# Transformer block: adaptive norms, latent and sliding-window attention, squared-ReLU MLP

A Trainium2 kernel in raw Bass for eight cores, and a series of changes to it. Each change is traced through the code, then its result is given.

`build_program` records one transformer block for 2048 tokens, in `NG = 4` groups of 512, as lists of operations for five queues. `S.op` and `S.dma` store a lambda together with the buffers that it reads and writes; `S.emit` turns the lists into instructions only at the end, when each lambda is called with its engine handle. The read and write lists, kept per `Buf`, are what order the engines. All SBUF tiles are slices of one arena, and most uses of the eight PSUM banks take them in rotation from `Rot`. After attention and the output projection, four MLP passes of `mlp_up` and `mlp_down` update `X1T` in place, and `final` scales each group by its root-mean-square factor in `RX2` and stores it.

## The inputs

The reference program's inputs, by name, type and shape, before any split over the cores:

~~~text
x: float32 [8, 2048, 1024]
c: float32 [8, 1024]
w_ada: float32 [1, 1024, 6144]
b_ada: float32 [1, 6144]
norm_mix_g: float32 [1, 1024]
w_in: float32 [1, 1024, 1440]
g_qa: float32 [1, 384]
w_qb: float32 [1, 384, 8, 96]
g_kva: float32 [1, 256]
w_kvb: float32 [1, 256, 8, 128]
sinks: float32 [1, 8]
w_o: float32 [1, 1024, 1024]
norm_mlp_g: float32 [1, 1024]
w_up: float32 [1, 1024, 4096]
w_down: float32 [1, 4096, 1024]
final_g: float32 [1024]
~~~

## The kernel

This version passes the check below. Parts that the changes do not touch are left out, as marked.

~~~python
import numpy as np
import concourse.bass as bass
import concourse.mybir as mybir
from concourse.bass_utils import run_bass_kernel_spmd
from contextlib import ExitStack
F32 = mybir.dt.float32
BF16 = mybir.dt.bfloat16
ALU = mybir.AluOpType
AF = mybir.ActivationFunctionType
T = 2048
D = 1024
NT = 16
KC = 8
NG = 4
EPS = 1e-6
NEG = -1.0e6
PH_ALL = "sa012x3yce"
def _sz(dt):
    return 2 if dt == BF16 else 4
class Alloc:
    def __init__(self, name, lo, hi, phases):
        self.name, self.lo, self.hi, self.phases = name, lo, hi, phases
        self.bufs = []
        self.overl = []
class Buf:
    __slots__ = ("name", "alloc", "w", "r", "dsem", "dcnt")
    def __init__(self, name, alloc=None):
        self.name, self.alloc = name, alloc
        self.w = None
# ... lines 30 to 44 left out
class Sched:
    ENGS = ["pe", "act", "dve", "pool", "sp"]
    def __init__(self):
        self.ops = {e: [] for e in self.ENGS}
        self.final = []
# ... lines 50 to 74 left out
    def op(self, eng, fn, r=(), w=()):
        o = Op(eng, fn)
        self._collect(o, r, w)
        self.ops[eng].append(o)
        return o
    def dma(self, q, fn, key, r=(), w=()):
        o = Op(q, fn)
        o.dma = True
        o.dbuf = key
        self._collect(o, r, w)
        key.dcnt += 16
        o.dval = key.dcnt
        self.ops[q].append(o)
        return o
    def emit(self, nc, es, block, handles):
        sem_budget = [0]
        def newsem(name):
            sem_budget[0] += 1
            return es.enter_context(nc.semaphore(name))
# ... lines 94 to 145 left out
        def _(h):
            run("pe", h)
        @block.scalar
        def _(h):
            run("act", h)
        @block.vector
        def _(h):
            run("dve", h)
        @block.gpsimd
        def _(h):
            run("pool", h)
        @block.sync
        def _(h):
            run("sp", h)
class Arena:
    def __init__(self, nbytes, plan):
        self.nbytes, self.plan = nbytes, plan
        self.allocs = []
        self.t = None
    def alloc(self, name, nbytes, phases):
        nbytes = (nbytes + 63) // 64 * 64
        lo = self.plan[name] if self.plan is not None else 0
# ... lines 168 to 223 left out
SBUF_BYTES = 207 * 1024
def build_program(plan=None):
    nc = bass.Bass("TRN2", target_bir_lowering=False)
    S = Sched()
    AR = Arena(SBUF_BYTES, plan)
    def din(name, shape, dt=F32):
        return nc.dram_tensor(name, list(shape), dt, kind="ExternalInput").ap()
# ... lines 231 to 244 left out
    out_d = nc.dram_tensor("out", [NG * 128, KC * 512], F32, kind="ExternalOutput").ap()
    es = ExitStack()
    with es:
        AR.t = es.enter_context(nc.sbuf_tensor("arena", [128, AR.nbytes // 2], BF16))
        PS = es.enter_context(nc.psum_tensor("ps", [128, 8, 512], F32))
        bankb = [Buf(f"bank{i}") for i in range(8)]
        def bk(i, rows=None, cols=None):
            r0, r1 = rows if rows else (0, 128)
            c0, c1 = cols if cols else (0, 512)
            return PS[r0:r1, i, c0:c1]
# ... lines 255 to 260 left out
        def tile1(name, shape, dtype, phases):
            a, v = region(name, shape, dtype, phases)
            return v, Buf(name, a)
# ... lines 264 to 269 left out
        CCOL, BADA, GQKV, SINK = COLS[:, 0:8], COLS[:, 8:56], COLS[:, 80:85], COLS[:, 88:96]
        GCOLS = COLS[:, 56:80].rearrange("p (a b) -> p a b", a=3, b=8)
# ... lines 272 to 359 left out
        NQ = 10
# ... lines 361 to 382 left out
        NSQ = 6
# ... lines 384 to 399 left out
        TK = [LATF[:, i, :] for i in range(2)]
# ... lines 401 to 421 left out
        PSTR = AR.nbytes // 2
        arena_handle = AR.t
        def rap(off, dims, parts=128):
            return bass.AP(tensor=arena_handle, offset=off, ap=[[PSTR, parts]] + [list(d) for d in dims])
        def v_tile_out(t):
            return rap(V_E0[t // 4] + (t % 4) * 768, [[192, 4], [128, 2], [1, 64]])
        def vaug(t, h):
            return rap(V_E0[t // 4] + (t % 4) * 768 + (h // 2) * 192 + (0 if h % 2 == 0 else 64), [[1, 128]])
        def swv_tile_out(t):
            return rap(SWV_E0 + t * 192, [[128, 2], [1, 64]])
        def swvaug(t, kv):
            return rap(SWV_E0 + t * 192 + (0 if kv == 0 else 64), [[1, 128]])
        def bcast_row(d_ap, n):
            return bass.AP(tensor=d_ap.tensor, offset=d_ap.offset, ap=[[0, 128], [1, n]])
        def mm(bank, rows, cols, lhsT, rhs, start, stop, r):
            S.op("pe", lambda h: h.matmul(bk(bank, rows, cols), lhsT=lhsT, rhs=rhs, start=start, stop=stop),
                 r=r, w=[bankb[bank]])
        def rstd_rows(bank, dst, bdst, nf):
            S.op("act", lambda h: h.activation(out=dst, in_=bk(bank), func=AF.Ln, scale=1.0 / nf, bias=EPSC),
                 r=[bankb[bank], bEPS], w=[bdst])
            S.op("act", lambda h: h.activation(out=dst, in_=dst, func=AF.Exp, scale=-0.5), r=[bdst], w=[bdst])
# ... lines 443 to 447 left out
        def ada_dma(n2, slot):
            S.dma("pool", lambda h: h.dma_start(out=WAD[slot].rearrange("p a b -> p (a b)"),
                                                in_=wada_d[n2 * 128:(n2 + 1) * 128, :]), bWAD[slot], w=[bWAD[slot]])
        def ada_items(n2, slot, bank, nxt=None):
            items = []
            for half in range(2):
                def go(half=half):
                    for k in range(8):
                        mm(bank, None, (half, half + 1), WAD[slot][:, k, half * 128:(half + 1) * 128], SILU[:, k:k + 1],
# ... lines 457 to 473 left out
        def x_square(k):
            S.op("act", lambda h: h.activation(out=SQX[k], in_=XT[:, k, :], func=AF.Square),
                 r=[bXD[k // 4], bXT[k]], w=[bSQX[k]])
        def x_sum(k, bank):
            mm(bank, None, None, ONESB, SQX[k], k == 0, k == 7, [bONES, bSQX[k]])
            if k == 7:
                rstd_rows(bank, RX, bRX, D)
        def x_scale(k, i=1):
            S.op("dve", lambda h: h.scalar_tensor_tensor(out=HTG[i][:, k, :], in0=XT[:, k, :], scalar=GC1[:, k:k + 1],
                                                         in1=RX, op0=ALU.mult, op1=ALU.mult),
                 r=[bXD[k // 4], bXT[k], bRX, bGC1], w=[bHTG[i][k]])
        class Rot:
            def __init__(self, banks):
                self.banks, self.i = banks, 0
            def next(self):
                b = self.banks[self.i % len(self.banks)]
                self.i += 1
                return b
# ... lines 492 to 508 left out
        def proj(rot, blk, after, G):
            HT, bHT = HTG[min(G, 1)], bHTG[min(G, 1)]
            return group(rot, None, None, [(WIN[blk][:, k, :], HT[:, k, :], [bWIN[blk], bHT[k]]) for k in range(8)], after)
        def it(fs, cost=1.0, tag=None):
            return [(cost, f, tag if i == len(fs) - 1 else None) for i, f in enumerate(fs)]
        def swa_streams(G, rot):
            def plus(eng, out, in_, m, r, w):
                if eng == "act":
                    S.op("act", lambda h: h.activation(out=out, in_=in_, func=AF.Identity, bias=BCOL[:, m:m + 1]), r=r + [bBCOL], w=w)
                else:
                    S.op("dve", lambda h: h.tensor_scalar(out=out, in0=in_, scalar1=BCOL[:, m:m + 1], scalar2=None, op0=ALU.add),
                         r=r + [bBCOL], w=w)
            def swk_after(b):
                plus("act" if G == 0 else "dve", SWK[:, G * 512:(G + 1) * 512], bk(b), 5, [bankb[b]], [bSWK[G]])
            def swq_after(c4):
                def f(b):
                    plus("act" if c4 % 2 == 0 or G == 0 else "dve", SWQ[:, :, c4, :],
                         bk(b).rearrange("p (a b) -> p a b", a=4, b=128), 6 + c4, [bankb[b]], [bSWQ[c4]])
                return f
            def swv_after(t):
                def f(b):
                    S.op("dve", lambda h: h.tensor_tensor(
                        out=swv_tile_out(t), in0=bk(b, None, (0, 128)).rearrange("p (a b) -> p a b", a=2, b=64),
                        in1=BIASV.rearrange("p (a b) -> p a b", a=2, b=64), op=ALU.add), r=[bankb[b], bBIASV], w=[bSWV[t]])
                return f
            HT, bHT = HTG[min(G, 1)], bHTG[min(G, 1)]
            k_ = it(proj(rot, 5, swk_after, G))
            q_ = [it(proj(rot, 6 + c4, swq_after(c4), G)) for c4 in range(4)]
            v_ = []
            for j in range(4):
                t = G * 4 + j
                v_.append(it(group(rot, None, (0, 128),
                                   [(HT[:, k, j * 128:(j + 1) * 128], WIN[10][:, k, :], [bWIN[10], bHT[k]]) for k in range(8)],
                                   swv_after(t)), 0.4, ("swa", t)))
            return k_, q_, v_
        def ada_stream(n2, rot):
            nxt = n2 + 2 if n2 + 2 < 24 else None
            st = {}
            def half(i):
                if i == 0:
                    st["it"] = ada_items(n2, n2 % 2, rot.next(), nxt)
                st["it"][i]()
# ... lines 551 to 561 left out
            def go(k):
                if k == 0:
                    st["b"] = rot.next()
                x_sum(k, st["b"])
            return it([lambda k=k: go(k) for k in range(8)])
        def csx_load(G):
            S.dma("sp", lambda h: h.dma_start(out=CSX, in_=csx_d[:, G * 512:(G + 1) * 512]), bCSX, w=[bCSX])
        squares_later = []
        def a_streams(G, rot):
            lat = {}
            def lat_after(m):
                def f(b):
                    s = sq_ctr[0] % NSQ
                    sq_ctr[0] += 1
                    lat[m] = s
                    if m < 2 and G > 0:
                        S.op("dve", lambda h: h.tensor_scalar(out=LATF[:, m, :], in0=bk(b), scalar1=BCOL[:, m:m + 1], scalar2=None,
                                                              op0=ALU.add), r=[bankb[b], bBCOL], w=[bLF[m]])
                        S.op("pool", lambda h: h.tensor_tensor(out=SQ[s], in0=LATF[:, m, :], in1=LATF[:, m, :], op=ALU.mult),
                             r=[bLF[m]], w=[bSQ[s]])
                        return
                    if m < 2:
                        S.op("act", lambda h: h.activation(out=LATF[:, m, :], in_=bk(b), func=AF.Identity, bias=BCOL[:, m:m + 1]),
                             r=[bankb[b], bBCOL], w=[bLF[m]])
                    else:
                        S.op("dve", lambda h: h.tensor_scalar(out=QRAW[:, m - 2, :], in0=bk(b), scalar1=GQKV[:, m - 2:m - 1],
                                                              scalar2=BCOL[:, 10 + m:11 + m], op0=ALU.mult, op1=ALU.add),
                             r=[bankb[b], bCOLS, bBCOL], w=[bQR[m - 2], bankr[b]])
                    def square():
                        S.op("act", lambda h: h.activation(out=SQ[s], in_=bk(b), func=AF.Square, bias=BCOL[:, m:m + 1]),
                             r=[bankb[b], bBCOL] + ([bankr[b]] if m >= 2 else []), w=[bSQ[s]])
                    if G == 0 and m >= 2:
                        squares_later.append(square)
                    else:
                        square()
# ... lines 597 to 615 left out
            def q_norm():
                S.op("dve", lambda h: h.tensor_tensor(out=CSX, in0=CSX, in1=RR[1], op=ALU.mult),
                     r=[bCSX, bRR[1]], w=[bCSX])
# ... lines 619 to 630 left out
            def rope_copy(h0):
                for hh in range(h0, h0 + 4):
                    S.op("dve", lambda h, hh=hh: h.tensor_copy(out=K_[G][64:128, hh, :], in_=KPE[64:128, :]),
                         r=[bKPE], w=[bK[G][hh][1]])
            def k_after(hp):
                def f(b):
                    for half in range(2):
                        hh = 2 * hp + half
                        copy_on("dve" if half and G > 0 else "act", K_[G][0:64, hh, :], bk(b, (half * 64, half * 64 + 64)),
                                [bankb[b]], [bK[G][hh][0]])
                return f
            def v_after(t):
                def f(b):
                    copy_on("dve", v_tile_out(t), bk(b).rearrange("p (a b c) -> p a b c", a=4, b=2, c=64),
                            [bankb[b]], [bV[G][t % 4]])
                return f
            def q_after(hh):
                qs = (G * 8 + hh) % NQ
                def f(b):
                    S.op("dve", lambda h: h.tensor_tensor(out=QG[qs], in0=bk(b), in1=CSX, op=ALU.mult),
                         r=[bankb[b], bCSX], w=[bQG[qs]])
                return f
            def v_ones():
                S.op("pool", lambda h: h.memset(rap(V_E0[G] + 64, [[192, 16], [1, 64]]), 1.0), w=[bVones[G]])
            HT, bHT = HTG[min(G, 1)], bHTG[min(G, 1)]
            lats = [it(proj(rot, m, lat_after(m), G)) for m in range(5)]
            kvstat = it(stat_items([0, 1], 0, 256, kv_norm))
            rope = [[(6.0, rope_add, None)], [(4.0, lambda: rope_copy(0), None)], [(4.0, lambda: rope_copy(4), None)]]
            kr = it(group(rot, (64, 128), None, [(WINR[:, k, :], HT[:, k, :], [bWINR, bHT[k]]) for k in range(8)], rope_after))
            qstat = it(stat_items([2, 3, 4], 1, 384, q_norm))
            kp = [it(group(rot, None, None, [(WKV[:, c, hp * 128:(hp + 1) * 128], KVN[:, c, :], [bWKV, bKN[c]])
                                             for c in range(2)], k_after(hp)), 1.5) for hp in range(4)]
            vp = [it(group(rot, None, None, [(KVN[:, c, j * 128:(j + 1) * 128], WKV[:, c, 512:1024], [bWKV, bKN[c]])
                                             for c in range(2)], v_after(G * 4 + j)), 1.5) for j in range(4)]
            vp.insert(0, [(0.0, v_ones, None)])
            qp = [it(group(rot, None, None, [(WQB[:, c, hh * 128:(hh + 1) * 128], QRAW[:, c, :], [bWQB, bQR[c]])
                                             for c in range(3)], q_after(hh)), 1.3, ("qp", G, hh)) for hh in range(8)]
            return lats, kvstat, kr, rope, qstat, kp, vp, qp
        def run_items(items):
            for _, f, _ in items:
                f()
        S.dma("sp", lambda h: h.dma_start(out=COLS, in_=cols_d), bCOLS, w=[bCOLS])
        S.op("dve", lambda h: h.memset(EPSC, EPS), w=[bEPS])
        S.op("dve", lambda h: h.memset(ONESB, 1.0), w=[bONES])
        S.op("act", lambda h: h.activation(out=SILU, in_=CCOL, func=AF.Silu), r=[bCOLS], w=[bSILU])
        S.op("act", lambda h: h.activation(out=SK8, in_=SINK, func=AF.Exp), r=[bCOLS], w=[bSK8])
        for hh in range(8):
            kv, g = hh // 4, hh % 4
            S.op("dve", lambda h, hh=hh, kv=kv, g=g: h.tensor_scalar(
                out=ESK[kv * 64:kv * 64 + 64, g * 128:(g + 1) * 128], in0=ONESB[kv * 64:kv * 64 + 64, :],
                scalar1=SK8[kv * 64:kv * 64 + 64, hh:hh + 1], scalar2=None, op0=ALU.mult),
                 r=[bSK8, bONES], w=[bESK])
        x_dma(0)
        csx_load(0)
        first = [4, 5, 6, 7, 0, 1, 2, 3]
        def win_dma(blk):
            S.dma("pool", lambda h: h.dma_start(out=WIN[blk].rearrange("p a b -> p (a b)"),
                                                in_=win_d[blk * 128:(blk + 1) * 128, :]), bWIN[blk], w=[bWIN[blk]])
        for i in range(4):
            ada_dma(first[i], (i + 2) % 8)
        for blk in (0, 1, 2, 3, 4):
            win_dma(blk)
        S.dma("pool", lambda h: h.dma_start(out=WINR.rearrange("p a b -> p (a b)"), in_=winr_d), bWINR, w=[bWINR])
        for i in range(4, 8):
            ada_dma(first[i], (i + 2) % 8)
        win_dma(5)
        S.dma("pool", lambda h: h.dma_start(out=WKV.rearrange("p a b -> p (a b)"), in_=wkv_d), bWKV, w=[bWKV])
        S.dma("pool", lambda h: h.dma_start(out=WQB.rearrange("p a b -> p (a b)"), in_=wqb_d), bWQB, w=[bWQB])
        S.dma("pool", lambda h: h.dma_start(out=IDENTB, in_=identf_d), bIDENT, w=[bIDENT])
        S.dma("pool", lambda h: h.dma_start(out=TRI, in_=tri_d), bTRI, w=[bTRI])
        for blk in (6, 7, 8, 9, 10):
            win_dma(blk)
        S.dma("pool", lambda h: h.dma_start(out=SMASK.rearrange("p a b c -> p (a b c)"), in_=smask_d), bSM, w=[bSM])
        S.op("pool", lambda h: h.memset(rap(SWV_E0 + 64, [[192, 16], [1, 64]]), 1.0), w=[bSWVones])
        rot0 = Rot([2, 3, 4, 5, 6, 7])
        for k in range(8):
            x_square(k)
        for i in range(4):
            for f in ada_items(first[i], (i + 2) % 8, i % 2):
                f()
            if i == 1:
                for k in range(8):
                    x_sum(k, 2)
        S.op("dve", lambda h: h.scalar_tensor_tensor(out=GC1, in0=MODCOL[:, 8:16], scalar=1.0, in1=GCOLS[:, 0, :],
                                                     op0=ALU.add, op1=ALU.mult),
             r=bMOD[4:8] + [bCOLS], w=[bGC1])
        for k in range(8):
            x_scale(k, 0)
        x_dma(1, [bWIN[10]])
        lats, kvstat, kr, rope, qstat, kp, vp, qp = a_streams(0, rot0)
        held = hold[0] = []
        for part in lats + [kr]:
            for _, f, _ in part:
                f()
        hold[0] = None
        for i in range(4, 8):
            for f in ada_items(first[i], (i + 2) % 8, i % 2):
                f()
        sh = MODCOL[:, 0:8]
        S.op("dve", lambda h: h.tensor_copy(out=SHC[:, :, 0], in_=sh), r=bMOD[0:4], w=[bSHC])
        S.op("dve", lambda h: h.tensor_tensor(out=SHL, in0=sh, in1=SHC[:, :, 0], op=ALU.subtract), r=bMOD[0:4] + [bSHC], w=[bSHL])
        S.op("dve", lambda h: h.tensor_copy(out=SHC[:, :, 1], in_=SHL), r=[bSHL], w=[bSHC])
        def bias_cols(blks, bank):
            for m in blks:
                for k in range(8):
                    if m == 10:
                        mm(bank, (64, 128), (20, 22), WINR[:, k, :], SHC[:, k, :], k == 0, k == 7, [bWINR, bSHC])
                    else:
                        mm(bank, None, (2 * m, 2 * m + 2), WIN[m][:, k, :], SHC[:, k, :], k == 0, k == 7, [bWIN[m], bSHC])
            m0, n = blks[0], len(blks)
            p0 = 64 if m0 == 10 else 0
            S.op("dve", lambda h: h.tensor_copy(out=BTMP[p0:128, m0:m0 + n, :], in_=bk(bank, (p0, 128), (2 * m0, 2 * m0 + 2 * n)).rearrange(
                "p (a b) -> p a b", a=n, b=2)), r=[bankb[bank]], w=[bBTMP])
            S.op("dve", lambda h: h.tensor_tensor(out=BCOL[p0:128, m0:m0 + n], in0=BTMP[p0:128, m0:m0 + n, 0],
                                                  in1=BTMP[p0:128, m0:m0 + n, 1], op=ALU.add), r=[bBTMP], w=[bBCOL])
        bias_cols([0, 1, 2, 3, 4], 0)
        bias_cols([10], 1)
        S.op("dve", lambda h: h.tensor_tensor(out=BCOL[:, 12:15], in0=BCOL[:, 2:5], in1=GQKV[:, 0:3], op=ALU.mult),
             r=[bBCOL, bCOLS], w=[bBCOL])
        for f in held[:5]:
            f()
        run_items(kvstat)
        for f in squares_later:
            f()
        held[5]()
        run_items(qstat)
        bias_cols([5], 0)
        for k in range(8):
            for i, col in enumerate((MODCOL, SHL)):
                S.op("pool", lambda h, k=k, i=i, col=col: h.tensor_scalar(
                    out=SHB[:, i, k, :], in0=ONESB, scalar1=col[:, k:k + 1], scalar2=None, op0=ALU.mult),
                     r=bMOD[0:4] + [bSHL, bONES], w=[bSHB])
        swk_, swq_, swv_ = swa_streams(0, rot0)
        for part in rope[:2] + [swk_]:
            run_items(part)
        for part in kp + vp + rope[2:]:
            run_items(part)
        run_items(qp[0])
        run_items(qp[1])
        def bias_v(bank):
            for k in range(8):
                for i in range(2):
                    mm(bank, None, (0, 128), SHB[:, i, k, :], WIN[10][:, k, :], k == 0 and i == 0, k == 7 and i == 1,
                       [bSHB, bWIN[10]])
            S.op("dve", lambda h: h.tensor_copy(out=BIASV, in_=bk(bank, None, (0, 128))), r=[bankb[bank]], w=[bBIASV])
        ada_dma(8, 0)
        ada_dma(9, 1)
        MLA_SCALE = float(96 ** -0.5)
        SWA_SCALE = 0.125
        SPAIRS = [(0, 1), (2, 3)]
        OBANKS = [4, 5]
        LAG = 2
        ctr = {"sp": 0, "pt": 0, "ob": 0, "nl": 0}
        class Unit:
            first = False
            last = False
        def mla_units(G, hh):
            units = []
            for j0 in range(0, 4 * G, 2):
                u = Unit()
                u.sc = [(0, j0, 0, 512, 0), (1, j0 + 1, 0, 512, 0)]
                u.msk = []
                u.exp = (0, 2, 0, 512)
                u.pv = [(j0, 0, 0, 512, 0), (j0 + 1, 1, 0, 512, 0)]
                units.append(u)
            u = Unit()
            u.sc = [(0, 4 * G, 0, 512, 0), (1, 4 * G + 1, 128, 512, 128), (1, 4 * G + 3, 0, 128, 384)]
            u.msk = [(0, 0, 128), (1, 0, 256)]
            u.exp = (0, 2, 0, 512)
            u.pv = [(4 * G, 0, 0, 512, 0), (4 * G + 1, 1, 128, 512, 128), (4 * G + 3, 1, 0, 128, 384)]
            units.append(u)
            u = Unit()
            u.sc = [(0, 4 * G + 2, 0, 256, 256)]
            u.msk = [(0, 0, 128)]
            u.exp = (0, 1, 0, 256)
            u.pv = [(4 * G + 2, 0, 0, 256, 256)]
            units.append(u)
            ob = OBANKS[ctr["ob"] % 2]
            ctr["ob"] += 1
            for u in units:
                u.kind, u.G, u.h, u.ob = "mla", G, hh, ob
            units[0].first = True
            units[-1].last = True
            return units
        def emit_scores(u):
            u.pair = SPAIRS[ctr["sp"] % 2]
            ctr["sp"] += 1
            if u.kind == "mla":
                qs = (u.G * 8 + u.h) % NQ
                opened = set()
                for (idx, j, c0, c1, q0) in u.sc:
                    b = u.pair[idx]
                    last = not u.msk and idx not in opened
                    S.op("pe", lambda h, j=j, c0=c0, c1=c1, q0=q0, b=b, st=(idx not in opened), last=last: h.matmul(
                        bk(b, None, (c0, c1)), lhsT=K_[j // 4][:, u.h, (j % 4) * 128:(j % 4 + 1) * 128],
                        rhs=QG[qs][:, q0:q0 + c1 - c0], start=st, stop=last, skip_group_check=True),
                         r=bK[j // 4][u.h] + [bQG[qs]], w=[bankb[b]])
                    opened.add(idx)
                for (idx, c0, c1) in u.msk:
                    b = u.pair[idx]
                    S.op("pe", lambda h, b=b, c0=c0, c1=c1: h.matmul(bk(b, None, (c0, c1)), lhsT=IDENTB, rhs=TRI[:, 0:c1 - c0],
                                                                     start=False, stop=True, skip_group_check=True),
                         r=[bIDENT, bTRI], w=[bankb[b]])
            else:
                n, kv = u.n, u.kv
                r0, r1 = kv * 64, kv * 64 + 64
                qv = SWQ[r0:r1, n % 4, :, :].rearrange("p a b -> p (a b)")
                for idx in ((0, 1) if n > 0 else (1,)):
                    tkt = n - 1 + idx
                    b = u.pair[idx]
                    mm(b, None, None, SWK[r0:r1, tkt * 128:(tkt + 1) * 128], qv, True, False, [bSWK[tkt // 4]] + bSWQ)
                    mm(b, None, None, IDENTB, SMASK[:, idx, kv, :], False, True, [bIDENT, bSM])
        def emit_exp(u):
            u.pt = p = ctr["pt"] % 3
            ctr["pt"] += 1
            if u.kind == "mla":
                i0, i1, c0, c1 = u.exp
                sc = MLA_SCALE
            else:
                i0, i1, c0, c1 = (0 if u.n > 0 else 1), 2, 0, 512
                sc = SWA_SCALE
            b0 = u.pair[0]
            if i1 - i0 == 2:
                S.op("act", lambda h: h.activation(out=PT[p][:, :, c0:c1], in_=PS[:, b0:b0 + 2, c0:c1], func=AF.Exp, scale=sc),
                     r=[bankb[b0], bankb[b0 + 1]], w=[bPT[p]])
            else:
                S.op("act", lambda h: h.activation(out=PT[p][:, i0, c0:c1], in_=bk(b0 + i0, None, (c0, c1)), func=AF.Exp, scale=sc),
                     r=[bankb[b0 + i0]], w=[bPT[p]])
        def norm_pair(nl, out_ap, in_num, in_ld, w):
            S.op("act", lambda h: h.activation(out=LD[nl], in_=LD[nl], func=AF.Exp, scale=-1.0), r=bLD[nl], w=bLD[nl])
            S.op("pool", lambda h: h.tensor_tensor(out=out_ap, in0=in_num, in1=in_ld, op=ALU.mult),
                 r=bNUM[nl] + bLD[nl], w=w)
        def emit_pv(u):
            p, ob = u.pt, u.ob
            if u.kind == "mla":
                for i, (j, idx, c0, c1, q0) in enumerate(u.pv):
                    S.op("pe", lambda h, j=j, idx=idx, c0=c0, c1=c1, q0=q0, st=u.first and i == 0,
                         sp_=u.last and i == len(u.pv) - 1: h.matmul(
                             bk(ob, None, (q0, q0 + c1 - c0)), lhsT=vaug(j, u.h), rhs=PT[p][:, idx, c0:c1], start=st, stop=sp_,
                             skip_group_check=True),
                         r=[bV[j // 4][j % 4], bVones[j // 4], bPT[p]], w=[bankb[ob]])
                if not u.last:
                    return
                odd = u.h % 2
# ... lines 875 to 878 left out
                u_dn = (0, 64) if odd else (64, 128)
                S.op("dve", lambda h: h.tensor_copy(out=NUM[nl][u_lo[0]:u_lo[1], :], in_=bk(ob, u_lo)),
                     r=[bankb[ob]], w=[bNUM[nl][odd]])
                def later():
                    S.op("act", lambda h: h.activation(out=LD[nl][u_lo[0]:u_lo[1], :], in_=bk(ob, u_dn), func=AF.Ln),
                         r=[bankb[ob]], w=[bLD[nl][odd]])
                    if odd:
# ... lines 886 to 923 left out
        def load_pass(q):
            load_up(q)
            load_down(q)
# ... lines 927 to 929 left out
        def run_deferred():
            while deferred:
                deferred.pop(0)()
# ... lines 933 to 940 left out
        def fill(c):
            budget[0] += c
            while filler and budget[0] >= filler[0][0]:
                budget[0] -= pop()
        def need(tag):
            while tag not in done:
                pop()
                budget[0] = 0.0
# ... lines 949 to 960 left out
        def x1_dma(G):
            S.dma("sp", lambda h: h.dma_start(out=X1T[G].rearrange("p a b -> p (a b)"), in_=xt_d[G * 128:(G + 1) * 128, :]),
                  bX1D[G], w=[bX1D[G]] + bX1[G])
        def flat(ls):
            return [x for l in ls for x in l]
# ... lines 966 to 976 left out
        sq2_ctr = [0]
        def square_of(G, k, eng="act", tree=False):
            s = sq2_ctr[0] % NSQ2
            sq2_ctr[0] += 1
            sq2[(G, k)] = s
            if eng == "act":
                S.op("act", lambda h: h.activation(out=SQ2[s], in_=X1T[G][:, k, :], func=AF.Square), r=[bX1[G][k]], w=[bSQ2[s]])
            else:
                S.op("pool", lambda h: h.tensor_tensor(out=SQ2[s], in0=X1T[G][:, k, :], in1=X1T[G][:, k, :], op=ALU.mult),
                     r=[bX1[G][k]], w=[bSQ2[s]])
            if tree:
                s0 = sq2[(G, max(k - 1, 0))]
                pool_sum(ACC2, bACC2, [SQ2[s0], SQ2[s]], [bSQ2[s0], bSQ2[s]], k, 8)
        def wo_items(G, rot, eng):
            mix = [([bMIXT[G][c]] if c < 4 else bMIXT[G][4]) for c in range(8)]
            items = []
            for fb in range(8):
                def after(b, fb=fb):
                    S.op("dve", lambda h: h.scalar_tensor_tensor(
                        out=X1T[G][:, fb, :], in0=bk(b), scalar=MODCOL[:, 16 + fb:17 + fb], in1=X1T[G][:, fb, :],
                        op0=ALU.mult, op1=ALU.add), r=[bankb[b], bMOD[8 + fb // 2], bX1D[G], bX1[G][fb]], w=[bX1[G][fb]])
                    square_of(G, fb, eng, tree=True)
                items += it(group(rot, None, None, [(WO[:, c, fb * 128:(fb + 1) * 128], MIXT[G][:, c, :], mix[c] + [bWO])
                                                    for c in range(8)], after))
            return items
        def c_wo(G, between=()):
            for i, (_, f, _) in enumerate(wo_items(G, rotC, "act")):
                if i % 8 == 0 and 3 <= i // 8 < 3 + len(between):
                    between[i // 8 - 3]()
                f()
        def adas(a, b):
            return [ada_stream(n2, rotB) for n2 in range(a, b)]
        for G in range(NG):
# ... lines 1010 to 1018 left out
            else:
                k_, q_, v_ = swa_streams(G, rotB)
                groups = [swap] + [k_] + q_ + v_
                if G + 1 < NG:
                    groups += spread([[]] * 3, scales) + [xnext]
            if G + 1 < NG:
                lats, kvstat, kr, rope, qstat, kp, vp, qp = a_streams(G + 1, rotB)
                body = lats + [kvstat, kr, qstat] + rope
                if G == 2:
                    filler += flat(spread(groups + body, adas(20, 24)) + kp + vp + qp)
# ... lines 1029 to 1035 left out
            else:
                filler += flat(groups[1:])
                S.dma("pool", lambda h: h.dma_start(out=WO.rearrange("p a b -> p (a b)"), in_=wo_d), bWO, w=[bWO])
                x1_dma(0)
                filler.append((0.0, lambda: x1_dma(1), None))
                filler += wo_items(0, rotB, "pool")
            order = []
            for hp in range(4):
                for hh in (2 * hp, 2 * hp + 1):
                    order += mla_units(G, hh)
                ns = [hp] if 0 < G < NG - 1 else [[], [0], [1], [2, 3]][hp]
                for n_ in ns:
                    for kv in range(2):
                        u = Unit()
                        u.kind, u.G, u.n, u.kv = "swa", G, 4 * G + n_, kv
                        u.ob = OBANKS[ctr["ob"] % 2]
                        ctr["ob"] += 1
                        order.append(u)
            left = len(order)
            for u in order:
                need(("swa", u.n) if u.kind == "swa" else ("qp", G, u.h))
# ... lines 1057 to 1060 left out
        while pending:
            emit_pv(pending.pop(0))
            run_deferred()
        S.op("dve", lambda h: h.scalar_tensor_tensor(out=GC2, in0=MODCOL[:, 32:40], scalar=1.0, in1=GCOLS[:, 1, :],
                                                     op0=ALU.add, op1=ALU.mult), r=bMOD[16:20] + [bCOLS], w=[bGC2])
        for g in range(2, NG):
            x1_dma(g)
        load_pass(0)
        rotC = Rot([0, 1, 2, 3])
        rotS = Rot([4, 5])
        def sums(G, tree=False):
            b = rotS.next()
            for k in ((7,) if tree else range(8)):
                s = sq2[(G, k)]
                mm(b, None, None, ONESB, SQ2[s], tree or k == 0, k == 7, [bONES, bSQ2[s]])
            rstd_rows(b, RX2, bRX2, D)
        tmp_ctr = [0]
        def in_parts(first, one, n):
            def turn(i):
                if i == 0:
                    first()
                else:
                    for k in range((i - 1) * 8 // n, i * 8 // n):
                        one(k)
            return [lambda i=i: turn(i) for i in range(n + 1)]
        def c_norm(G):
            def one(k):
                t_ = tmp_ctr[0] % 3
                tmp_ctr[0] += 1
                S.op("dve", lambda h: h.scalar_tensor_tensor(
                    out=TMP[t_], in0=X1T[G][:, k, :], scalar=GC2[:, k:k + 1], in1=RX2, op0=ALU.mult, op1=ALU.mult),
                     r=[bX1[G][k], bGC2, bRX2], w=[bTMP[t_]])
                S.op("act", lambda h: h.activation(out=H2T[G][:, k, :], in_=TMP[t_], func=AF.Identity,
                                                   bias=MODCOL[:, 24 + k:25 + k]),
                     r=[bTMP[t_], bMOD[12 + k // 2]], w=[bH2[G][k]])
            return in_parts(lambda: sums(G, True), one, 4)
        rotU = Rot([0, 1, 2, 3])
        rotD = Rot([4, 5, 6, 7])
        rt_ctr = [0]
        def mlp_up(q, G):
            s_, us = q % 2, (q * 4 + G) % 2
            for fc in range(8):
                b = rotU.next()
                for k in range(8):
                    mm(b, None, None, WUP[s_][:, k, fc * 128:(fc + 1) * 128], H2T[G][:, k, :], k == 0, k == 7,
                       [bWUP[s_], bH2[G][k]])
                rs = rt_ctr[0] % 3
                rt_ctr[0] += 1
                S.op("act", lambda h, b=b, rs=rs: h.activation(out=TMP[rs], in_=bk(b), func=AF.Relu), r=[bankb[b]], w=[bTMP[rs]])
                S.op("act", lambda h, rs=rs, fc=fc: h.activation(out=UT[us][:, fc, :], in_=TMP[rs], func=AF.Square),
                     r=[bTMP[rs]], w=[bUT[us][fc]])
        def mlp_down(q, G, between=()):
            s_, us = q % 2, (q * 4 + G) % 2
            for fb in range(8):
                if 3 <= fb < 3 + len(between):
                    between[fb - 3]()
                b = rotD.next()
                for fc in range(8):
                    mm(b, None, None, WDN[s_][:, fc, fb * 128:(fb + 1) * 128], UT[us][:, fc, :], fc == 0, fc == 7,
                       [bWDN[s_], bUT[us][fc]])
                S.op("dve", lambda h, b=b, fb=fb: h.scalar_tensor_tensor(
                    out=X1T[G][:, fb, :], in0=bk(b), scalar=MODCOL[:, 40 + fb:41 + fb], in1=X1T[G][:, fb, :],
                    op0=ALU.mult, op1=ALU.add), r=[bankb[b], bMOD[20 + fb // 2], bX1[G][fb]], w=[bX1[G][fb]])
                if q == 3:
                    square_of(G, fb, tree=G < NG - 1)
                    if G == NG - 1 and fb % 3 == 2:
                        S.op("act", lambda h, fb=fb: h.activation(out=X1T[G][:, fb, :], in_=X1T[G][:, fb, :], func=AF.Copy,
                                                                  scale=GCOLS[:, 2, fb:fb + 1]),
                             r=[bX1[G][fb], bCOLS], w=[bX1[G][fb]])
        def final(G):
            last = G == NG - 1
            def one(k):
                if last and k % 3 == 2:
                    S.op("pool", lambda h: h.tensor_tensor(out=X1T[G][:, k, :], in0=X1T[G][:, k, :], in1=RX2, op=ALU.mult),
                         r=[bX1[G][k], bRX2], w=[bX1[G][k]])
                else:
                    S.op("dve", lambda h: h.scalar_tensor_tensor(
                        out=X1T[G][:, k, :], in0=X1T[G][:, k, :], scalar=GCOLS[:, 2, k:k + 1], in1=RX2, op0=ALU.mult, op1=ALU.mult),
                         r=[bX1[G][k], bCOLS, bRX2], w=[bX1[G][k]])
                k0 = k if last else k - 1
                if last or k % 2:
                    od = S.dma("sp", lambda h: h.dma_start(
                        out=out_d[G * 128:(G + 1) * 128, k0 * 512:(k + 1) * 512],
                        in_=X1T[G][:, k0:k + 1, :].rearrange("p a b -> p (a b)")), bX1[G][k], r=bX1[G][k0:k + 1])
                    S.final.append(od)
            return in_parts(lambda: sums(G, not last), one, 4)
        for G in range(1, NG):
            c_wo(G, c_norm(G - 1))
        load_pass(1)
        mlp_up(0, 0)
        for f in c_norm(NG - 1):
            f()
        seq = [(q, G) for q in range(4) for G in range(NG)]
        for i, (q, G) in enumerate(seq):
            if i + 1 < len(seq):
                mlp_up(*seq[i + 1])
            mlp_down(q, G, final(G - 1) if q == 3 and G > 0 else ())
            if G == NG - 1 and q + 2 < 4:
                load_pass(q + 2)
        for f in final(NG - 1):
            f()
        block = es.enter_context(nc.Block())
        S.emit(nc, es, block, None)
    return nc
def _host_consts():
    identf = np.eye(128, dtype=np.float32)
    i = np.arange(32)
    freqs = 10000.0 ** (-(i % 16).astype(np.float64) / 16.0)
    ang = freqs[:, None] * np.arange(T, dtype=np.float64)[None, :]
    sgn = np.where(i < 16, -1.0, 1.0)[:, None]
    csx = np.concatenate([np.ones((64, T)), np.cos(ang), np.sin(ang) * sgn], axis=0).astype(np.float32)
    tk = np.arange(128)[:, None]
    tq = np.arange(128)[None, :]
    tri = np.where(tk <= tq, 0.0, NEG)
    tri = np.concatenate([tri, tri], axis=1).astype(np.float32)
    smask = np.zeros((128, 2, 2, 4, 128), dtype=np.float32)
    for kv in range(2):
        for g in range(4):
            h = kv * 4 + g
            slope = 2.0 ** (-(h + 1))
            d_own = (tq - tk).astype(np.float64)
            d_prev = (128 + tq - tk).astype(np.float64)
            smask[:, 1, kv, g, :] = np.where(tk <= tq, -slope * d_own * 8.0, NEG)
            smask[:, 0, kv, g, :] = np.where(tk > tq, -slope * d_prev * 8.0, NEG)
    return identf, csx, tri, smask.reshape(128, 2048)
def _tiles(w, nblk, bc):
    c = w.shape[0] // 128
    return np.ascontiguousarray(w.reshape(c, 128, nblk, bc).transpose(2, 1, 0, 3).reshape(nblk * 128, c * bc))
_NC_CACHE = {}
def kernel(x, c, w_ada, b_ada, norm_mix_g, w_in, g_qa, w_qb, g_kva, w_kvb, sinks,
           w_o, norm_mlp_g, w_up, w_down, final_g):
    f = lambda a: np.ascontiguousarray(np.asarray(a, dtype=np.float32))
    x, c = f(x), f(c)
    w_in0 = f(w_in)[0]
    o3 = 672
    swq = w_in0[:, o3:o3 + 512].reshape(D, 2, 4, 64).transpose(0, 2, 1, 3).reshape(D, 512)
    kr = w_in0[:, 640:672]
    win_l = np.concatenate([w_in0[:, 384:640], w_in0[:, 0:384], w_in0[:, o3 + 512:o3 + 640], swq, w_in0[:, o3 + 640:1440]], axis=1)
    winr_l = np.concatenate([kr, kr[:, 16:32], kr[:, 0:16]], axis=1)
    wqb0 = f(w_qb)[0]
    wqb_l = np.concatenate([wqb0[:, :, 0:96], wqb0[:, :, 80:96], wqb0[:, :, 64:80]], axis=2).reshape(384, 1024)
    wkvb0 = f(w_kvb)[0]
    wkv_l = np.concatenate([wkvb0[:, :, 0:64].reshape(256, 512), wkvb0[:, :, 64:128].reshape(256, 512)], axis=1)
    wo0 = f(w_o)[0]
    wo_swa = wo0[512:].reshape(2, 4, 64, D).transpose(1, 0, 2, 3).reshape(512, D)
    wo_l = np.concatenate([wo0[:512], wo_swa], axis=0)
    wdn_l = f(w_down)[0].reshape(4, 8, 128, 1024).transpose(0, 2, 1, 3).reshape(512, 8192)
    identf, csx, tri, smask = _host_consts()
    col = lambda a: f(a).reshape(-1, 128).T
    shared = {
        "wada": _tiles(f(w_ada)[0], 24, 256), "win": _tiles(win_l, 11, 128),
        "winr": _tiles(winr_l, 1, 64), "wqb": _tiles(wqb_l, 1, 1024), "wkv": _tiles(wkv_l, 1, 1024),
# ... lines 1213 to 1216 left out
    for b in range(8):
        m = dict(shared)
        m["xt"] = np.ascontiguousarray(x[b].reshape(NG, 512, KC, 128).transpose(0, 3, 2, 1).reshape(NG * 128, KC * 512))
        cols = np.zeros((128, 96), dtype=np.float32)
        cols[:, 0:8] = c[b].reshape(8, 128).T
        cols[:, 8:56] = col(f(b_ada)[0])
        cols[:, 56:80] = np.concatenate([col(norm_mix_g), col(norm_mlp_g), col(final_g)], axis=1)
        cols[:, 80:85] = np.concatenate([col(g_qa), col(g_kva)], axis=1)
        cols[:, 88:96] = f(sinks)[0][None, :]
        m["cols"] = cols
        in_maps.append(m)
    if "nc" not in _NC_CACHE:
        _NC_CACHE["nc"] = build_program(place(build_program(), SBUF_BYTES))
    nc = _NC_CACHE["nc"]
    res = run_bass_kernel_spmd(nc, in_maps, core_ids=list(range(8)))
    outs = []
    for b in range(8):
        o = np.asarray(res.results[b]["out"], dtype=np.float32).reshape(NG, 128, KC, 512)
        outs.append(o.transpose(0, 3, 2, 1).reshape(T, D))
    return np.stack(outs, axis=0)
~~~

## The check

Each version is built for the chip and then run in the instruction-level simulator with its race detector on. The run must end, and the outputs must be finite and agree with the reference within bounds. A version can fail by a data race (a PSUM bank conflict among them), a semaphore race, a deadlock, NaN or inf, wrong values, a read of memory that it has not written, or a refusal by the build. The simulator fills memory that was never written with NaN and refuses most reads of bytes that still belong to an earlier tile.

## Change 1, to the kernel above

~~~diff
--- before.py
+++ after.py
@@ -750,23 +750,20 @@
         for f in held[:5]:
             f()
         run_items(kvstat)
-        for f in squares_later:
-            f()
         held[5]()
-        run_items(qstat)
         bias_cols([5], 0)
-        for k in range(8):
-            for i, col in enumerate((MODCOL, SHL)):
-                S.op("pool", lambda h, k=k, i=i, col=col: h.tensor_scalar(
-                    out=SHB[:, i, k, :], in0=ONESB, scalar1=col[:, k:k + 1], scalar2=None, op0=ALU.mult),
-                     r=bMOD[0:4] + [bSHL, bONES], w=[bSHB])
         swk_, swq_, swv_ = swa_streams(0, rot0)
-        for part in rope[:2] + [swk_]:
+        for part in [qstat] + rope[:2] + [swk_]:
             run_items(part)
         for part in kp + vp + rope[2:]:
             run_items(part)
         run_items(qp[0])
         run_items(qp[1])
+        for k in range(8):
+            for i, col in enumerate((MODCOL, SHL)):
+                S.op("dve", lambda h, k=k, i=i, col=col: h.tensor_scalar(
+                    out=SHB[:, i, k, :], in0=ONESB, scalar1=col[:, k:k + 1], scalar2=None, op0=ALU.mult),
+                     r=bMOD[0:4] + [bSHL, bONES], w=[bSHB])
         def bias_v(bank):
             for k in range(8):
                 for i in range(2):
@@ -775,6 +772,13 @@
             S.op("dve", lambda h: h.tensor_copy(out=BIASV, in_=bk(bank, None, (0, 128))), r=[bankb[bank]], w=[bBIASV])
         ada_dma(8, 0)
         ada_dma(9, 1)
+        S.op("act", lambda h: h.activation(out=SK8, in_=SINK, func=AF.Exp), r=[bCOLS], w=[bSK8])
+        for hh in range(8):
+            kv, g = hh // 4, hh % 4
+            S.op("dve", lambda h, hh=hh, kv=kv, g=g: h.tensor_scalar(
+                out=ESK[kv * 64:kv * 64 + 64, g * 128:(g + 1) * 128], in0=ONESB[kv * 64:kv * 64 + 64, :],
+                scalar1=SK8[kv * 64:kv * 64 + 64, hh:hh + 1], scalar2=None, op0=ALU.mult),
+                 r=[bSK8, bONES], w=[bESK])
         MLA_SCALE = float(96 ** -0.5)
         SWA_SCALE = 0.125
         SPAIRS = [(0, 1), (2, 3)]
~~~

The change drops the `squares_later` loop, runs `qstat` after `bias_cols([5], 0)`, moves the `SHB` writes to the vector engine after `qp[1]`, and computes `SK8` and `ESK` again after the `ada_dma` calls. Two things are to be checked: whether every `SQ` slot that `qstat` sums in group 0 is written beforehand, and whether `SHB` and `ESK` are complete before their readers run.

In group 0, `held[:5]` runs the five `lat_after` bodies. They take five consecutive values of `sq_ctr[0]` modulo `NSQ = 6`, so five different `SQ` slots, and `lat[m] = s` records each. For m 0 and 1 the branch calls `square()` at once. For m 2, 3 and 4 the test `if G == 0 and m >= 2:` only appends the closure to `squares_later`, and the loop that called those three closures is deleted.

`stat_items([2, 3, 4], 1, 384, q_norm)` still sums exactly these three blocks when `qstat` runs. Three slots in the arena are therefore read without their square ever having been written, which the check counts as a read of unwritten memory.

`SHB` still receives 16 writes with `w=[bSHB]`, all recorded before `bias_v` is defined, and `bias_v` reads under `bSHB`. The second `SK8` and `ESK` writes recompute the same values from `SINK` and `ONESB`, under `w=[bSK8]` and `w=[bESK]`, before the attention loop is recorded. That place holds; the missing squares decide.

Verdict: it reads memory that it has not written, or goes out of bounds.

Result: the version read memory that it had not written, or went out of bounds.

~~~text
RuntimeError: Attempt to read data for sbuf tensor arena (id: 6) accessed memory that's uninitialized
~~~

## Change 2, to the kernel above

~~~diff
--- before.py
+++ after.py
@@ -1122,28 +1122,82 @@
                     out=X1T[G][:, fb, :], in0=bk(b), scalar=MODCOL[:, 40 + fb:41 + fb], in1=X1T[G][:, fb, :],
                     op0=ALU.mult, op1=ALU.add), r=[bankb[b], bMOD[20 + fb // 2], bX1[G][fb]], w=[bX1[G][fb]])
                 if q == 3:
-                    square_of(G, fb, tree=G < NG - 1)
-                    if G == NG - 1 and fb % 3 == 2:
-                        S.op("act", lambda h, fb=fb: h.activation(out=X1T[G][:, fb, :], in_=X1T[G][:, fb, :], func=AF.Copy,
-                                                                  scale=GCOLS[:, 2, fb:fb + 1]),
-                             r=[bX1[G][fb], bCOLS], w=[bX1[G][fb]])
+                    square_of(G, fb, tree=True)
         def final(G):
-            last = G == NG - 1
+            shared = G == NG - 2
             def one(k):
-                if last and k % 3 == 2:
+                if shared and k % 2:
+                    S.op("act", lambda h: h.activation(out=X1T[G][:, k, :], in_=X1T[G][:, k, :], func=AF.Copy,
+                                                       scale=GCOLS[:, 2, k:k + 1]), r=[bX1[G][k], bCOLS], w=[bX1[G][k]])
                     S.op("pool", lambda h: h.tensor_tensor(out=X1T[G][:, k, :], in0=X1T[G][:, k, :], in1=RX2, op=ALU.mult),
                          r=[bX1[G][k], bRX2], w=[bX1[G][k]])
                 else:
                     S.op("dve", lambda h: h.scalar_tensor_tensor(
                         out=X1T[G][:, k, :], in0=X1T[G][:, k, :], scalar=GCOLS[:, 2, k:k + 1], in1=RX2, op0=ALU.mult, op1=ALU.mult),
                          r=[bX1[G][k], bCOLS, bRX2], w=[bX1[G][k]])
-                k0 = k if last else k - 1
-                if last or k % 2:
+                if k % 2:
                     od = S.dma("sp", lambda h: h.dma_start(
-                        out=out_d[G * 128:(G + 1) * 128, k0 * 512:(k + 1) * 512],
-                        in_=X1T[G][:, k0:k + 1, :].rearrange("p a b -> p (a b)")), bX1[G][k], r=bX1[G][k0:k + 1])
+                        out=out_d[G * 128:(G + 1) * 128, (k - 1) * 512:(k + 1) * 512],
+                        in_=X1T[G][:, k - 1:k + 1, :].rearrange("p a b -> p (a b)")), bX1[G][k], r=bX1[G][k - 1:k + 1])
                     S.final.append(od)
-            return in_parts(lambda: sums(G, not last), one, 4)
+            return in_parts(lambda: sums(G, True), one, 4)
+        bXH = [[Buf(f"XH{k}_{i}", bX1[NG - 1][0].alloc) for i in range(2)] for k in range(8)]
+        bRXH = [Buf(f"RXH{i}", bRX2.alloc) for i in range(2)]
+        def last_down(q, G, between):
+            s_, us = q % 2, (q * 4 + G) % 2
+            sq0 = sq2_ctr[0]
+            sq2_ctr[0] += 8
+            slots = [(sq0 + k) % NSQ2 for k in range(8)]
+            rs = [4, 5]
+            bSQH = [[Buf(f"SQH{k}_{i}", bSQ2[slots[k]].alloc) for i in range(2)] for k in range(8)]
+            def norm(i):
+                c0, c1 = i * 256, i * 256 + 256
+                def total():
+                    b = rotS.next()
+                    for k in range(8):
+                        mm(b, None, (c0, c1), ONESB, SQ2[slots[k]][:, c0:c1], k == 0, k == 7, [bONES, bSQH[k][i]])
+                    S.op("act", lambda h: h.activation(out=RX2[:, c0:c1], in_=bk(b, None, (c0, c1)), func=AF.Ln, scale=1.0 / D, bias=EPSC),
+                         r=[bankb[b], bEPS], w=[bRXH[i]] + ([] if i else [bRX2]))
+                    S.op("act", lambda h: h.activation(out=RX2[:, c0:c1], in_=RX2[:, c0:c1], func=AF.Exp, scale=-0.5),
+                         r=[bRXH[i]], w=[bRXH[i]])
+                def one(k):
+                    if k % 3 == 2:
+                        S.op("pool", lambda h: h.tensor_tensor(out=X1T[G][:, k, c0:c1], in0=X1T[G][:, k, c0:c1], in1=RX2[:, c0:c1],
+                                                               op=ALU.mult), r=[bXH[k][i], bRXH[i]], w=[bXH[k][i]])
+                    else:
+                        S.op("dve", lambda h: h.scalar_tensor_tensor(
+                            out=X1T[G][:, k, c0:c1], in0=X1T[G][:, k, c0:c1], scalar=GCOLS[:, 2, k:k + 1], in1=RX2[:, c0:c1],
+                            op0=ALU.mult, op1=ALU.mult), r=[bXH[k][i], bCOLS, bRXH[i]], w=[bXH[k][i]])
+                    if k % 2:
+                        od = S.dma("sp", lambda h: h.dma_start(
+                            out=out_d[G * 128:(G + 1) * 128, :].rearrange("p (k t) -> p k t", k=8)[:, k - 1:k + 1, c0:c1],
+                            in_=X1T[G][:, k - 1:k + 1, c0:c1]), bXH[k][i], r=[bXH[k - 1][i], bXH[k][i]])
+                        S.final.append(od)
+                return in_parts(total, one, 4)
+            def half(i, between):
+                c0, c1 = i * 256, i * 256 + 256
+                for fb in range(8):
+                    if 1 <= fb < 1 + len(between):
+                        between[fb - 1]()
+                    b = rotD.next()
+                    for fc in range(8):
+                        mm(b, None, (c0, c1), WDN[s_][:, fc, fb * 128:(fb + 1) * 128], UT[us][:, fc, c0:c1], fc == 0, fc == 7,
+                           [bWDN[s_], bUT[us][fc]])
+                    S.op("dve", lambda h, b=b, fb=fb: h.scalar_tensor_tensor(
+                        out=X1T[G][:, fb, c0:c1], in0=bk(b, None, (c0, c1)), scalar=MODCOL[:, 40 + fb:41 + fb],
+                        in1=X1T[G][:, fb, c0:c1], op0=ALU.mult, op1=ALU.add),
+                         r=[bankb[b], bMOD[20 + fb // 2], bX1[G][fb]], w=[bXH[fb][i]] + ([] if i else [bX1[G][fb]]))
+                    S.op("act", lambda h, fb=fb: h.activation(out=SQ2[slots[fb]][:, c0:c1], in_=X1T[G][:, fb, c0:c1], func=AF.Square),
+                         r=[bXH[fb][i]], w=[bSQH[fb][i]] + ([] if i else [bSQ2[slots[fb]]]))
+                    if fb % 3 == 2:
+                        S.op("act", lambda h, fb=fb: h.activation(out=X1T[G][:, fb, c0:c1], in_=X1T[G][:, fb, c0:c1], func=AF.Copy,
+                                                                  scale=GCOLS[:, 2, fb:fb + 1]),
+                             r=[bXH[fb][i], bCOLS], w=[bXH[fb][i]])
+            half(0, between)
+            between = norm(0)
+            half(1, between)
+            for f in norm(1):
+                f()
         for G in range(1, NG):
             c_wo(G, c_norm(G - 1))
         load_pass(1)
@@ -1154,11 +1208,12 @@
         for i, (q, G) in enumerate(seq):
             if i + 1 < len(seq):
                 mlp_up(*seq[i + 1])
+            if i + 1 == len(seq):
+                last_down(q, G, final(G - 1))
+                break
             mlp_down(q, G, final(G - 1) if q == 3 and G > 0 else ())
             if G == NG - 1 and q + 2 < 4:
                 load_pass(q + 2)
-        for f in final(NG - 1):
-            f()
         block = es.enter_context(nc.Block())
         S.emit(nc, es, block, None)
     return nc
~~~

The change finishes the last group's down projection in two 256-column halves through `last_down`, with per-half buffers, and splits the second-last group's final scaling across engines. Two things are to be checked: whether the eight `slots` are distinct so each square in `SQ2` survives until `total`, and whether second-half writes to `X1T`, `SQ2` and `RX2` follow all earlier whole-tile uses.

`slots` takes eight consecutive counts from `sq0`, modulo `NSQ2`. The kernel above writes eight squares of group 3 in `mlp_down` and only then multiplies all eight in `sums(G, False)`, which needs `NSQ2` of at least 8, so the eight slots differ. The first-half square lists `bSQ2[slots[fb]]` as a write and so waits for the slot's earlier readers; `total` reads all eight under `bSQH[k][i]`.

Second-half writes touch columns 256 to 511 and list only per-half buffers as written. The first one to each tile has a first-half counterpart on the same engine that writes the whole-tile buffer: the `X1T` update on the vector engine (`bX1[G][fb]`), the square on the scalar engine (`bSQ2`), the `AF.Ln` there (`bRX2`). The later ones read the per-half buffer that it wrote, and so follow it. `final(2)` runs as five items at `fb` 1 to 5 of `half(0, between)`, so its four pool and four vector reads of `RX2` are recorded before `norm(0)`.

The Trainium skill's PSUM page calls both queues strict FIFO. That first write starts behind its counterpart, whose waits have then been met, and the halves share no column.

Verdict: it passes the check.

Result: the version passed the check.

## Change 3, on top of change 2

~~~diff
--- before.py
+++ after.py
@@ -1174,7 +1174,7 @@
                             in_=X1T[G][:, k - 1:k + 1, c0:c1]), bXH[k][i], r=[bXH[k - 1][i], bXH[k][i]])
                         S.final.append(od)
                 return in_parts(total, one, 4)
-            def half(i, between):
+            for i in range(2):
                 c0, c1 = i * 256, i * 256 + 256
                 for fb in range(8):
                     if 1 <= fb < 1 + len(between):
@@ -1193,10 +1193,8 @@
                         S.op("act", lambda h, fb=fb: h.activation(out=X1T[G][:, fb, c0:c1], in_=X1T[G][:, fb, c0:c1], func=AF.Copy,
                                                                   scale=GCOLS[:, 2, fb:fb + 1]),
                              r=[bXH[fb][i], bCOLS], w=[bXH[fb][i]])
-            half(0, between)
-            between = norm(0)
-            half(1, between)
-            for f in norm(1):
+                between = norm(i)
+            for f in between:
                 f()
         for G in range(1, NG):
             c_wo(G, c_norm(G - 1))
~~~

The change turns the function `half` into a `for i in range(2)` loop inside `last_down`, with `between` reassigned to `norm(i)` at the end of each pass. Two things are to be checked: whether `between` holds the right items in each pass and in the closing loop, and whether each stored lambda uses its own pass's `c0` and `c1` when `S.emit` runs it.

`between` enters `last_down` as the five items of `final(2)`, and pass 0 calls them at `fb` 1 to 5. The line `between = norm(i)` stands after the `fb` loop, so pass 1 calls the items of `norm(0)` and the closing loop those of `norm(1)`. Each call of `norm` has its own `c0, c1`. This place holds.

The `c0, c1` of the loop are now variables of `last_down`, shared by both passes. `mm` receives its column tuple and the sliced `UT` at once, so pass 0's matmuls do fill bank columns 0 to 255. The three stored lambdas bind at most `b` and `fb` as defaults; they look up `c0` and `c1` when `S.emit` calls them, after `last_down` has returned, and find 256 and 512.

Pass 0 therefore reads bank columns 256 to 511, which its matmuls did not compute, and adds them to the second half of `X1T`. Columns 0 to 255 never receive the last down projection, and their squares in `SQ2` are never refreshed, so `norm(0)` scales them by a foreign sum. Group 3 is stored wrong.

Verdict: it gives wrong values.

Result: the version gave wrong values.

~~~text
output 0 (8, 2048, 1024): relative error 5.248e-01 (under 2e-2 is asked for); farthest at (6, 1900, 528): 9.466835975646973 for -6.474727630615234
~~~

## Change 4, on top of change 2

~~~diff
--- before.py
+++ after.py
@@ -1193,10 +1193,8 @@
                         S.op("act", lambda h, fb=fb: h.activation(out=X1T[G][:, fb, c0:c1], in_=X1T[G][:, fb, c0:c1], func=AF.Copy,
                                                                   scale=GCOLS[:, 2, fb:fb + 1]),
                              r=[bXH[fb][i], bCOLS], w=[bXH[fb][i]])
-            half(0, between)
-            between = norm(0)
-            half(1, between)
-            for f in norm(1):
+                between = norm(i)
+            for f in between:
                 f()
         for G in range(1, NG):
             c_wo(G, c_norm(G - 1))
~~~

The change replaces the closing lines of `last_down` with an assignment `between = norm(i)`, indented as the body of `half`, and a loop that runs the items of `between`. Two things are to be checked: whether `half` runs for both column halves of the last group, and whether the `between` of the closing loop holds the second half's `norm` items.

`half` holds the last group's down-projection matmuls, its `X1T` updates and its squares. In the version it starts from, `half(0, between)` and `half(1, between)` call it. Both lines are deleted, and the new `between = norm(i)` is indented as the last statement of `half` itself, so it adds no call. `last_down` only defines the function; neither column half of group 3 gets the matmuls, updates or squares of its last pass.

The closing loop stands at the level of `last_down`, where `between` is still the parameter, passed as `final(G - 1)` with G = 3. An assignment inside `half` could only change that function's own local name. The loop thus runs the five items of `final(2)`: one sum and eight blocks, with four stores to rows 256 to 383 of `out_d`.

`norm` is not called either, and its `one` holds the stores of group 3. The main loop leaves by `break` right after `last_down`. Rows 384 to 511 of `out_d`, tokens 1536 to 2047 of every batch entry, are never stored. The queues all finish, and a quarter of the output is not the result.

Verdict: it gives wrong values.

Result: the version gave wrong values.

~~~text
output 0 (8, 2048, 1024): relative error 5.000e-01 (under 2e-2 is asked for); farthest at (2, 2002, 728): 0.0 for 10.308751106262207
~~~
